# A change to a kernel

A Trainium2 kernel in raw Bass. Each change is traced through the code before it is run; then its result is given, and at the end why.

## The inputs

From the reference program:

~~~python
D_MODEL = 1024
BATCH = 1
SEQ = 256
DEPTH = 1
HEAD_DIM = 64
N_HEADS_MOBA = 8
N_HEADS_RWKV = 8
W_MOBA = N_HEADS_MOBA * HEAD_DIM
W_RWKV = N_HEADS_RWKV * HEAD_DIM
MOBA_BLOCK = 256
MOBA_TOPK = 3
Q_CHUNK = 32
NUM_BUCKETS = 32
MAX_DISTANCE = 1024
D_FF = 2816
DECAY_LORA = 64
AAA_LORA = 64
GATE_LORA = 160
RMS_EPS = 1e-6
GN_EPS = HEAD_DIM * 1e-5
IN_COLS = 3 * W_MOBA + 3 * W_RWKV + 2 * D_MODEL
kernel_name = "hybrid_moba_rwkv7_macaron"
_drawn_inputs = setup_inputs
def setup_inputs(seed: int = 0) -> dict:
    key = jax.random.key(seed)
    ks = iter(jax.random.split(key, 48))
    L, D = DEPTH, D_MODEL
    nrm = lambda shape, s: s * jax.random.normal(next(ks), shape, jnp.float32)
    uni = lambda shape, lo, hi: jax.random.uniform(next(ks), shape, jnp.float32, lo, hi)
    return {
        "x": jax.random.normal(next(ks), (BATCH, SEQ, D), jnp.float32),
        "rel_bias": nrm((NUM_BUCKETS, N_HEADS_MOBA), 0.1),
        "norm_ffn1": 1.0 + nrm((L, D), 0.05),
        "ffn1_gate": _dense(next(ks), (L, D, D_FF), D),
        "ffn1_up": _dense(next(ks), (L, D, D_FF), D),
        "ffn1_down": _dense(next(ks), (L, D_FF, D), D_FF),
        "norm_mix": 1.0 + nrm((L, D), 0.05),
        "w_in": _dense(next(ks), (L, D, IN_COLS), D),
        "mix_rkv": uni((L, 3, W_RWKV), 0.0, 1.0),
        "mix_wag": uni((L, 3, D), 0.0, 1.0),
        "w_lora_a": _dense(next(ks), (L, D, DECAY_LORA), D),
        "w_lora_b": _dense(next(ks), (L, DECAY_LORA, W_RWKV), DECAY_LORA, 0.1),
        "w0": uni((L, W_RWKV), -6.5, -1.5),
        "a_lora_a": _dense(next(ks), (L, D, AAA_LORA), D),
        "a_lora_b": _dense(next(ks), (L, AAA_LORA, W_RWKV), AAA_LORA, 0.1),
        "a0": nrm((L, W_RWKV), 0.1),
        "g_lora_a": _dense(next(ks), (L, D, GATE_LORA), D),
        "g_lora_b": _dense(next(ks), (L, GATE_LORA, W_RWKV), GATE_LORA),
        "k_k": 0.85 + nrm((L, W_RWKV), 0.05),
        "k_a": 1.0 + nrm((L, W_RWKV), 0.05),
        "r_k": nrm((L, N_HEADS_RWKV, HEAD_DIM), 0.1),
        "ln_x_w": 1.0 + nrm((L, W_RWKV), 0.05),
        "ln_x_b": nrm((L, W_RWKV), 0.02),
        "proj_a": _dense(next(ks), (L, W_MOBA, D), W_MOBA),
        "proj_b": _dense(next(ks), (L, W_RWKV, D), W_RWKV),
        "w_out": _dense(next(ks), (L, D, D), D),
        "norm_ffn2": 1.0 + nrm((L, D), 0.05),
        "ffn2_gate": _dense(next(ks), (L, D, D_FF), D),
        "ffn2_up": _dense(next(ks), (L, D, D_FF), D),
        "ffn2_down": _dense(next(ks), (L, D_FF, D), D_FF),
        "norm_final": 1.0 + nrm((D,), 0.05),
    }
def setup_inputs(seed=0):
    import zlib
    import numpy as np
    out = dict(_drawn_inputs(seed))
    spreads = {}
    factors = {'rel_bias': 6.669,
     'w_lora_a': 8.0,
     'w_lora_b': 8.0,
     'a_lora_a': 4.762,
     'a_lora_b': 4.783,
     'a0': 4.563,
     'k_k': 5.559,
     'k_a': 3.994,
     'ln_x_w': 4.118,
     'ln_x_b': 8.0,
     'norm_ffn2': 2.935}
    for name, (base, spread) in spreads.items():
        noise = np.random.default_rng([zlib.crc32(name.encode()), seed]).standard_normal(out[name].shape)
        drawn = base * np.exp(spread * noise) if base else spread * noise
        out[name] = __import__('jax').numpy.asarray(drawn.astype(out[name].dtype))
    for name, factor in factors.items():
        out[name] = (out[name] * factor).astype(out[name].dtype)
    return out
~~~

## The kernel

This version passes the check below. Parts that the changes do not touch are left out, as marked.

~~~python
from contextlib import ExitStack
import concourse.bass as bass
from concourse import mybir
import numpy as np
F32 = mybir.dt.float32
F32R = mybir.dt.float32r
ALU = mybir.AluOpType
ACT = mybir.ActivationFunctionType
P = 128
T = 256
D = 1024
KD = D // P
# ... lines 13 to 15 left out
H = 8
HD = 64
WM = H * HD
HT = WM // P
C = 64
NCH = T // C
# ... lines 22 to 24 left out
GN_EPS = HD * 1e-5
# ... lines 26 to 28 left out
EXP_HALF = float(np.exp(-0.5))
# ... lines 30 to 40 left out
VECS = {}
for _name, _cols in (("norm_ffn1", KD), ("norm_mix", KD), ("norm_ffn2", KD), ("norm_final", KD),
                     ("mix_wag", 3 * KD), ("mix_rkv", 3 * HT), ("w0", HT), ("a0", HT), ("k_k", HT),
# ... lines 44 to 53 stand in the diff
def shape_constants():
# ... lines 55 to 73 stand in the diff
    exact = NB // 2
    large = exact + (np.log(np.maximum(n, exact).astype(np.float32) / np.float32(exact))
                     / np.float32(np.log(MAXD / exact)) * np.float32(NB - exact)).astype(np.int32)
    bucket = np.where(n < exact, n, np.minimum(large, NB - 1))
    c[:NB, C_HOT:C_HOT + 384] = np.arange(NB)[:, None] == bucket[None, :]
    c[:H, C_NEG:C_NEG + 384] = np.where(dist < 0, NEG, 0.0)[None, :]
# ... lines 80 to 91 left out
ab_ready v_ready kc_ready
s_done logits negmax exp_done prob_ready pt_done pt_ready pv_done ya_hi ya_lo
vt_done vt_ready tok_done tok_ready
# ... lines 95 to 101 stand in the diff
def trunk(nc, A, consts, out):
    bias_dram = nc.dram_tensor("bias_rows", (H, 384), F32, kind="Internal").ap()
    with ExitStack() as ctx:
        def sb(name, shape, dt=F32, scope=ctx):
            return scope.enter_context(nc.sbuf_tensor(name, shape, dt))
        sg = {n: ctx.enter_context(nc.semaphore(n)) for n in SIGNALS}
        w_landed = [ctx.enter_context(nc.semaphore(f"w_landed{i}")) for i in range(2)]
        bank = [ctx.enter_context(nc.psum_tensor(f"bank{i}", [P, 512], F32)) for i in range(8)]
# ... lines 110 to 113 left out
        cst = sb("cst", [P, C_ALL])
# ... lines 115 to 118 left out
        bias_sb = sb("bias_sb", [H, 384])
        idle = sb("idle", [P, 2])
        def mat(name):
            return cst[:, CCOL[name]:CCOL[name] + P]
        ident, flip = mat("ident"), mat("flip")
        rstd2 = rstd[:, 0:T].unsqueeze(1).to_broadcast([P, 2, T])
        def v(name, i):
            return vec[:, VECS[name][0] + i:VECS[name][0] + i + 1]
        with ExitStack() as sc:
# ... lines 128 to 137 left out
            rel = sb("rel", [NB, H], scope=sc)
        with ExitStack() as mix:
            def mb(name, shape, dt=F32, scope=mix):
                return sb(name, shape, dt, scope)
# ... lines 142 to 149 left out
            aa = mb("aa", [P, HT, T])
            AR = mb("AR", [P, 2, HT, T])
            kt = mb("kt", [P, HT, T])
# ... lines 153 to 157 left out
            inv_run = dec[:, :, 1:C + 1]
            dpc = one[:, :, 0:C]
            bc, kc = kkn, tmp
            xa0, xa1 = gates[:, 0:KD], gates[:, KD:2 * KD]
            diff = AR[:, :, :, :].rearrange("p a j t -> p (a j) t")
            run_t = run[:, :, 1:C + 1]
            run_before = run[:, :, 0:C]
            run_end = run[:, :, C:C + 1]
            with ExitStack() as sc:
# ... lines 167 to 177 left out
                flat = aa[:].rearrange("p j t -> p (j t)")
# ... lines 179 to 185 left out
                idec = mb("idec", [P, HT * NCH, C + 1], scope=sc)
            with ExitStack() as sc:
                bias_w = mb("bias_w", [P, H, T], scope=sc)
                bias = mb("bias", [P, H, T], scope=sc)
                lg = mb("lg", [P, 2, 3 * P], scope=sc)
                pt = mb("pt", [P, 2, 3 * P], scope=sc)
                stat = mb("stat", [P, H, 8], scope=sc)
            with ExitStack() as sc:
# ... lines 194 to 210 stand in the diff
                pa = mb("pa", [P, 2, 2, T], scope=sc)
                mg = mb("mg", [P, KD, T], scope=sc)
# ... lines 213 to 218 stand in the diff
        gate_w = [A["ffn1_gate"][0].rearrange("(c p) f -> p c f", p=P),
                  A["ffn2_gate"][0].rearrange("(c p) f -> p c f", p=P)]
        up_w = [A["ffn1_up"][0].rearrange("(c p) f -> p c f", p=P),
# ... lines 222 to 230 left out
        def vector_rows(engine, name, signal):
            (at, cols), src = VECS[name], A[name]
            flat = {1: "d -> d", 2: "l d -> (l d)", 3: "l a d -> (l a d)"}[len(src.shape)]
            src = (src if len(src.shape) == 1 else src.rearrange(flat)).rearrange("(c p) -> c p", p=P)
            engine.dma_start(vec_rows[at:at + cols, :], src).then_inc(signal, 16)
        block = ctx.enter_context(nc.Block())
        @block.sync
        def _(sp):
            def load(n, half, slot, src, kts=KD, first=0):
                if not isinstance(n, int) or n >= 2:
                    sp.wait_ge(sg["lo_ready"], n - 1)
                sp.dma_start(raw[slot][:, first:first + kts], src).then_inc(w_landed[slot], 16)
            xs = A["x"][0].rearrange("(j p) d -> p j d", p=P)
            sp.dma_start(cst[:, 0:P], consts[:, 0:P]).then_inc(sg["ident_in"], 16)
# ... lines 245 to 247 left out
            for f, base, down in FFN:
                load(base, base // 2, 0, gate_w[f][:, :, 0:W])
                if f == 0:
                    sp.dma_start(cst[:, P:C_ALL], consts[:, P:C_ALL]).then_inc(sg["const_in"], 16)
# ... lines 252 to 296 left out
        def _(pool):
            def squares(q, signal, first, step, pairs=4):
                for c in range(pairs):
# ... lines 300 to 305 left out
                    else:
# ... lines 307 to 309 left out
                        nc.gpsimd.tensor_tensor(sqsum[:], sqsum[:], sq[:], ALU.add).then_inc(sg["sq_sum"], 1)
# ... lines 311 to 331 left out
            def mixed(which, dst, signal):
# ... lines 333 to 336 left out
                nc.gpsimd.tensor_tensor(dst, dst, h_m[:, :, 1:T + 1], ALU.add).then_inc(signal, 1)
# ... lines 338 to 342 left out
            pool.dma_start(bias_w[:], bass.AP(bias_dram.tensor, 0, [[1, P], [384, H], [1, T]])).then_inc(sg["bias_in"], 16)
# ... lines 344 to 346 left out
        def _(act):
# ... lines 348 to 354 left out
            def rms_root(q, cols=slice(0, T + 2)):
                act.wait_ge(sg["mean_sq"], q + 1)
                nc.scalar.activation(rstd[:, cols], bank[4][:, cols], ACT.Sqrt,
                                     bias=cst[:, C_EPS:C_EPS + 1]).then_inc(sg["rms_ready"], 1)
# ... lines 359 to 463 left out
            for q in range(4):
# ... lines 465 to 467 left out
                arr = (vt, None, bct, kct)[q]
                dst = AX[:, 0, :, 0:HD] if arr is None else arr[:, 0].rearrange("p (h n) -> p h n", n=HD)
                nc.scalar.activation(dst, bank[0][:].rearrange("p (h n) -> p h n", n=HD),
                                     ACT.Copy).then_inc(sg["vt_ready"], 1)
            def norm_square(J):
                ts = slice(J * P, (J + 1) * P)
                act.wait_ge(sg["gdiff"], J + 1)
                nc.scalar.activation(tmp[:, :, ts], yy[:, :, ts], ACT.Square).then_inc(sg["gsq"], 1)
            def norm_root(J):
                act.wait_ge(sg["gvar"], J + 1)
                nc.scalar.activation(gs[:, 0:H], bank[NORM_BANKS[J][1]][:, 0:H], ACT.Sqrt,
                                     bias=cst[:, C_EPS + 1:C_EPS + 2]).then_inc(sg["gstd"], 1)
            for J in range(2):
# ... lines 481 to 487 stand in the diff
                for lev in range(5):
                    if J and lev == 2:
                        norm_root(0)
# ... lines 491 to 497 stand in the diff
                    nc.scalar.activation(AS[:, 4 * g:4 * g + 4], bank[2 + g][:].rearrange("p (h n) -> p h n", n=P),
                                         ACT.Copy).then_inc(sg["as_ready"], 1)
                if J == 0:
                    hi_at(N_PROJ + 1)
                    act.wait_ge(sg["mix_taken"], 20)
                    for i in range(8):
                        gate = gates[:, 2 * i:2 * i + 2]
# ... lines 505 to 512 stand in the diff
                    norm_square(1)
                    norm_root(1)
                act.wait_ge(sg["yb_ready"], J + 1)
                nc.scalar.activation(ybhi[:, :, J * P:(J + 1) * P], kt[:, :, J * P:(J + 1) * P],
                                     ACT.Copy).then_inc(sg["yb_hi"], 1)
# ... lines 518 to 554 left out
        def _(dve):
# ... lines 556 to 644 left out
            nc.vector.tensor_tensor(bias_sb[:], bank[6][0:H, 0:384], cst[0:H, C_NEG:C_NEG + 384],
                                    ALU.add).then_inc(sg["bias_row_sb"], 1)
# ... lines 647 to 653 left out
            def take(c):
                dve.wait_ge(sg["multiplied"], N_RKV + c + 1)
                src = bank[c % 2][:].rearrange("p (m t) -> p m t", m=2)
# ... lines 657 to 663 left out
                else:
                    dst = (rkv[:, 2 * c:2 * c + 2, 1:T + 1] if c < 6 else qk[:, 2 * (c - 6):2 * (c - 6) + 2] if c < 10
# ... lines 666 to 668 left out
            def shift_mix(which, dst, chunk):
                dve.wait_ge(sg["mix_taken"], chunk)
                src = rkv[:, which * HT:(which + 1) * HT]
# ... lines 672 to 679 left out
            def logits(i):
# ... lines 681 to 685 left out
                nc.vector.tensor_tensor(lg[:, i % 2, 0:2 * P], s[:, 0:2 * P], bias[:, i, 0:2 * P],
                                        ALU.add).then_inc(sg["logits"], 1)
                nc.vector.tensor_tensor(lg[:, i % 2, 2 * P:3 * P], s[:, 2 * P:3 * P], bias[:, i, P:2 * P],
                                        ALU.add).then_inc(sg["logits"], 1)
# ... lines 690 to 708 left out
            for c in range(20):
                take(c)
                if 11 <= c < 11 + H:
# ... lines 712 to 714 left out
                if c == 2:
                    dve.wait_ge(sg["h_diff"], 1)
                    for i in range(KD):
                        nc.vector.scalar_tensor_tensor(out=xa1[:, i], in0=diff[:, i], scalar=v("mix_wag", KD + i),
                                                       in1=h_m1[:, i], op0=ALU.mult,
                                                       op1=ALU.add).then_inc(sg["xa_ready"], 1)
# ... lines 721 to 730 left out
                if c == 6:
                    dve.wait_ge(sg["decay_ready"], 2)
                    dve.wait_ge(sg["pads_zero"], 5)
                    link(nc.vector.tensor_tensor_scan(run[:].rearrange("p a b -> p (a b)"),
                                                      dec[:].rearrange("p a b -> p (a b)"),
                                                      one[:].rearrange("p a b -> p (a b)"), 0.0,
                                                      ALU.mult, ALU.add))
                    link(nc.vector.tensor_tensor_scan(dec[:].rearrange("p a b -> p (a b)"),
                                                      idec[:].rearrange("p a b -> p (a b)"),
                                                      one[:].rearrange("p a b -> p (a b)"), 0.0,
                                                      ALU.mult, ALU.add))
                    dve.wait_ge(sg["a_ready"], HT)
                    for j in range(HT):
                        last = nc.vector.tensor_scalar(kt[:, j], aa[:, j], 1.0, v("k_a", j), ALU.subtract, ALU.mult)
                    link(last)
                    link(nc.vector.scalar_tensor_tensor(out=k[:], in0=kt[:], scalar=1.0, in1=k[:],
                                                        op0=ALU.add, op1=ALU.mult))
                if c == 7:
                    nc.vector.tensor_tensor(view(kt), view(k), inv_run, ALU.mult)
# ... lines 750 to 756 stand in the diff
                        last = nc.vector.scalar_tensor_tensor(out=r[:, j], in0=r[:, j], scalar=v("r_k", j), in1=k[:, j],
                                                              op0=ALU.mult, op1=ALU.mult)
                    last.then_inc(sg["rkk_ready"], 1)
                if c == 9:
# ... lines 761 to 763 left out
                    nc.vector.tensor_copy(wide(tmp), ks[:, 16:32].unsqueeze(2).to_broadcast([P, 16, HD]))\
                        .then_inc(sg["kk_inv"], 1)
                    dve.wait_ge(sg["rkk_sum"], 1)
                    nc.vector.tensor_copy(wide(r), bank[6][:, 0:16].unsqueeze(2).to_broadcast([P, 16, HD]))\
# ... lines 768 to 777 left out
                if c == 11:
                    dve.wait_ge(sg["kk_scaled"], 2)
                    link(nc.vector.tensor_tensor(aa[:], kkn[:], aa[:], ALU.mult))
                if c == 12:
                    link(nc.vector.tensor_tensor(view(aa), view(aa), inv_run, ALU.mult))
                    nc.vector.scalar_tensor_tensor(out=AR[:, 0].rearrange("p j (q c) -> p (j q) c", c=C),
                                                   in0=view(kkn), scalar=-1.0, in1=run_before,
                                                   op0=ALU.mult, op1=ALU.mult).then_inc(sg["ab_ready"], 1)
                if c == 13:
                    dve.wait_ge(sg["ab_ready"], 2)
                    nc.vector.tensor_tensor(view(bc), view(aa), run_end.to_broadcast([P, HT * NCH, C]),
                                            ALU.mult).then_inc(sg["kc_ready"], 1)
                    nc.vector.tensor_tensor(view(kc), view(kt), run_end.to_broadcast([P, HT * NCH, C]),
                                            ALU.mult).then_inc(sg["kc_ready"], 1)
                if c == 15:
                    dve.wait_ge(sg["bonus_done"], 2)
                    for j in range(HT):
                        last = nc.vector.tensor_scalar(k[:, j], k[:, j], v("ln_x_b", j), None, ALU.add)
# ... lines 796 to 798 left out
            for q in range(4):
                if q == 1:
                    dve.wait_ge(sg["ya_hi"], 4)
                    nc.vector.tensor_tensor(yalo[:, 3], bank[5][:, 0:T], yahi[:, 3].bitcast(F32),
                                            ALU.subtract).then_inc(sg["ya_lo"], 1)
                dve.wait_ge(sg["vt_done"], 2 * q + 2)
# ... lines 805 to 811 stand in the diff
                nc.vector.tensor_tensor(yy[:, :, ts], yy[:, :, ts],
                                        bank[NORM_BANKS[J][0]][:].rearrange("p (j t) -> p j t", j=HT),
                                        ALU.subtract).then_inc(sg["gdiff"], 1)
            def norm_scale(J):
                dve.wait_ge(sg["gstd"], J + 1)
                link(nc.vector.reciprocal(gs[:, H:2 * H], gs[:, 0:H]))
                nc.vector.tensor_copy(gx[:].rearrange("p j (a n) -> p (j a) n", a=2),
                                      gs[:, H:2 * H].unsqueeze(2).to_broadcast([P, H, HD])).then_inc(sg["gscale"], 1)
            def norm_apply(J):
                ts = slice(J * P, (J + 1) * P)
                dve.wait_ge(sg["gspread"], J + 1)
                link(nc.vector.tensor_tensor(yy[:, :, ts], yy[:, :, ts],
                                             bank[NORM_BANKS[J][0]][:].rearrange("p (j t) -> p j t", j=HT), ALU.mult))
                dve.wait_ge(sg["bonus_done"], 3)
                for j in range(HT):
                    last = nc.vector.scalar_tensor_tensor(out=yy[:, j, ts], in0=yy[:, j, ts], scalar=v("ln_x_w", j),
                                                          in1=k[:, j, ts], op0=ALU.mult, op1=ALU.add)
                link(last)
# ... lines 830 to 854 stand in the diff
                    if J and lev == 3:
                        norm_scale(0)
# ... lines 857 to 869 stand in the diff
                    .then_inc(sg["tok_ready"], 1)
# ... lines 871 to 879 stand in the diff
                for c in range(2):
                    src = bank[6 + c][:].rearrange("p (a j n) -> p a j n", a=2, j=HT)
                    ends = dpc.rearrange("p (j q) n -> p j q n", q=NCH)[:, :, 2 * J + c]
                    nc.vector.tensor_tensor(phi[:, c, 0], src[:, 0], ends, ALU.add)
                    last = nc.vector.tensor_copy(phi[:, c, 1], src[:, 1])
                    if J == 0 and c == 0:
                        nc.vector.tensor_copy(state[:, 1], src[:, 1])
                last.then_inc(sg["phi_ready"], 1)
                dve.wait_ge(sg["phi_ready"], J + 1)
                for c in range(2):
                    q = 2 * J + c
                    if 1 <= q <= 2:
                        dve.wait_ge(sg["st_done"], q)
                        for b in range(2):
                            bs = slice(64 * b, 64 * b + 64)
                            nc.vector.tensor_tensor(state[bs, q + 1], phi[bs, c, 1],
                                                    bank[2 + b][bs, 0:HT * C].rearrange("p (j n) -> p j n", n=C),
                                                    ALU.add).then_inc(sg["st_ready"], 1)
            norm_centre(1)
            norm_scale(1)
            for J in range(2):
                if J:
                    norm_apply(1)
                dve.wait_ge(sg["yb_hi"], J + 1)
                ts = slice(J * P, (J + 1) * P)
                nc.vector.tensor_tensor(yblo[:, :, ts], kt[:, :, ts], ybhi[:, :, ts].bitcast(F32),
                                        ALU.subtract).then_inc(sg["yb_lo"], 1)
# ... lines 907 to 922 left out
            for c in range(4):
# ... lines 924 to 928 left out
                nc.vector.tensor_tensor(mg[:, 2 * c:2 * c + 2], mg[:, 2 * c:2 * c + 2], pa[:, c % 2],
                                        ALU.add).then_inc(sg["merged"], 1)
# ... lines 931 to 939 left out
            for c in range(4):
                dve.wait_ge(sg["multiplied"], N_OUT + c + 1)
                nc.vector.tensor_tensor(x[:, 2 * c:2 * c + 2], x[:, 2 * c:2 * c + 2], bank2(4 + c % 2),
                                        ALU.add).then_inc(sg["x_mix"], 1)
# ... lines 944 to 958 left out
        def _(pe):
            mm = nc.tensor.matmul
            def part(dst, lhsT, rhs, start=False):
                return mm(dst, lhsT, rhs, start=start, stop=True, skip_group_check=True)
# ... lines 963 to 990 left out
            def ffn(f, base, down, q):
# ... lines 992 to 998 left out
                if f == 0:
                    pe.wait_ge(sg["vec_in"], 16 * len(VECS))
                    nc.tensor.transpose(bank[5][:, 0:NVEC], vec_rows[:], ident[0:NVEC, 0:NVEC]).then_inc(sg["vecT"], 1)
# ... lines 1002 to 1032 left out
            nc.tensor.transpose(bank[7][:, 0:KD], vec_rows[0:KD], ident[0:KD, 0:KD]).then_inc(sg["gain1_T"], 1)
# ... lines 1034 to 1091 left out
            for j in range(HT):
                dst = bank[4 + j // 2][:, (j % 2) * T:(j % 2 + 1) * T]
# ... lines 1094 to 1098 left out
            def attend(i):
                if i < H:
                    j, bs = i // 2, slice(64 * (i % 2), 64 * (i % 2) + 64)
# ... lines 1102 to 1109 left out
                if 1 <= i <= H:
# ... lines 1111 to 1117 left out
                    nc.tensor.transpose(b[:, 2 * P:3 * P], lg[:, h % 2, P:2 * P], ident).then_inc(sg["pt_done"], 1)
                if i >= 2:
                    h = i - 2
                    j, bs = h // 2, slice(64 * (h % 2), 64 * (h % 2) + 64)
# ... lines 1122 to 1130 left out
            for c in range(10, 12):
                pe.wait_ge(sg["lo_ready"], N_RKV + c + 1)
                pe.wait_ge(sg["mix_taken"], c - 1)
                for j in range(2):
                    ts = slice(j * P, (j + 1) * P)
                    dst = bank[c % 2][:, j * T:(j + 1) * T]
# ... lines 1137 to 1149 left out
                for q in range(2 * (c - 10), 2 * (c - 10) + 2):
                    last = mm(bank[4 + q % 2][:], flip, bias_w[:, 2 * q:2 * q + 2], start=True, stop=True)
# ... lines 1152 to 1157 left out
            for q in range(4):
                if q == 1:
                    attend(9)
                for J in range(2):
# ... lines 1162 to 1165 left out
                    for j in range(HT):
                        src = (vv[:, j], AR[:, 0, j], bc[:, j], kc[:, j])[q]
                        last = nc.tensor.transpose(bank[J][:, j * P:(j + 1) * P], src[:, J * P:(J + 1) * P], ident)
                    last.then_inc(sg["vt_done"], 1)
            def norm_mean(J):
                pe.wait_ge(sg["y_ready"], 2 * J + 2)
                mm(bank[NORM_BANKS[J][0]][:], mat("head_mean"), yy[:, :, J * P:(J + 1) * P], start=True,
                   stop=True).then_inc(sg["gmean"], 1)
            def norm_var(J):
                pe.wait_ge(sg["gsq"], J + 1)
                for j in range(HT):
                    last = part(bank[NORM_BANKS[J][1]][:, 2 * j:2 * j + 2], tmp[:, j, J * P:(J + 1) * P],
                                mat("head_mean")[:, 0:P:HD], j == 0)
                last.then_inc(sg["gvar"], 1)
            def norm_spread(J):
                pe.wait_ge(sg["gscale"], J + 1)
# ... lines 1182 to 1239 stand in the diff
                        norm_spread(0)
                pe.wait_ge(sg["tok_ready"], 5 + J)
# ... lines 1242 to 1254 stand in the diff
                    for c in range(2):
                        cs = slice(64 * c, 64 * c + 64)
                        part(bank[6 + c][bs, j * C:(j + 1) * C], AS[cs, h, 0:HD], bct[cs, J, hc], j == 0)
                for h in range(H):
                    j, bs, hc = h // 2, slice(64 * (h % 2), 64 * (h % 2) + 64), slice(h * HD, (h + 1) * HD)
                    for c in range(2):
                        cs = slice(64 * c, 64 * c + 64)
                        psi = bank[6 + c][bs, (HT + j) * C:(HT + j + 1) * C]
                        part(psi, bct[cs, J, hc], AS[cs, h, HD:P])
                        last = part(psi, kct[cs, J, hc], vt[cs, J, hc])
# ... lines 1265 to 1277 stand in the diff
                        continue
                    if q >= 2:
                        pe.wait_ge(sg["st_ready"], 2 * (q - 1))
                    if q < NCH - 1:
                        for h in range(H):
                            j, bs = h // 2, slice(64 * (h % 2), 64 * (h % 2) + 64)
                            last = part(bank[2 + h % 2][bs, j * C:(j + 1) * C], phi[bs, c, 0, j], state[bs, q, j],
                                        j == 0)
# ... lines 1286 to 1292 stand in the diff
                if m == 0 and c < 2:
                    pe.wait_ge(sg["lo_ready"], N_PROJ + c + 1)
                if m == 0 and c >= 2:
# ... lines 1296 to 1310 left out
            pe.wait_ge(sg["yb_lo"], 2)
# ... lines 1312 to 1362 left out
~~~

## The check

Each version is built for the chip and then run in the instruction-level simulator with its race detector on. The run must end, and the outputs must be finite and agree with the reference within bounds. A version can fail by a data race, a semaphore race, a deadlock, NaN or inf, wrong values, a read of memory that it has not written, or a refusal by the build. The simulator fills memory that was never written with NaN and refuses most reads of bytes that still belong to an earlier tile. The race detector takes semaphore waits and drains, with what follows from them, as order. Queue order serves between TensorE's matmuls and transposes, except in the row-tile case below; on another engine it does not order a compute instruction's write after an earlier compute instruction's read, whatever the distance. It also counts as data races, when nothing orders them, two engines on one PSUM bank and 32-partition quadrant, reads included; two matmuls from different row tiles of one tiling mode into one bank and quadrant; and two Pool instructions in which different Q7 cores both read or both write the same 16 partitions, the cores being counted from each operand's start partition. A wait on an engine's compute instruction covers its earlier compute instructions. Most reads of SBUF or PSUM bytes last written under another tensor's name are refused, padding included.

## Change 1, to the kernel above

~~~diff
--- before.py
+++ after.py
@@ -44,10 +44,11 @@
                      ("k_a", HT), ("r_k", HT), ("ln_x_w", HT), ("ln_x_b", HT)):
     VECS[_name] = (sum(c for _, c in VECS.values()), _cols)
 NVEC = sum(c for _, c in VECS.values())
-CONSTS = ("ident", "flip", "mean_d", "head_sum", "head_mean", "low_a", "low_r", "g2", "lev2", "lev4",
-          "lev8", "lev16", "lev32")
+CONSTS = ("ident", "flip", "mean_d", "head_sum", "head_mean")
+MASKS = ("eye", "low_a", "low_r", "g2", "lev2", "lev4", "lev8", "lev16", "lev32")
 CCOL = {name: i * P for i, name in enumerate(CONSTS)}
-C_SUI, C_EPS = len(CONSTS) * P, len(CONSTS) * P + HD
+MCOL = {name: len(CONSTS) * P + i * C for i, name in enumerate(MASKS)}
+C_EPS = len(CONSTS) * P + len(MASKS) * C
 C_HOT = C_EPS + 2
 C_NEG = C_HOT + 384
 C_ALL = C_NEG + 384
@@ -55,19 +56,21 @@
     c = np.zeros((P, C_ALL), np.float32)
     i = np.arange(P)[:, None]
     j = np.arange(P)[None, :]
-    same = i // C == j // C
     eye = i == j
     mats = {
         "ident": eye, "flip": i + j == P - 1, "mean_d": np.full((P, P), 1.0 / D),
         "head_sum": i // HD == j // HD, "head_mean": (i // HD == j // HD) / HD,
-        "low_a": same & (i < j), "low_r": same & (i <= j),
-        "g2": eye | ((i // 2 == j // 2) & (i < j)),
+    }
+    t, s = i % C, np.arange(C)[None, :]
+    masks = {
+        "eye": t == s, "low_a": t < s, "low_r": t <= s, "g2": (t == s) | ((t // 2 == s // 2) & (t < s)),
     }
     for b in (2, 4, 8, 16, 32):
-        mats[f"lev{b}"] = eye | ((i // (2 * b) == j // (2 * b)) & (i // b % 2 == 1) & (j // b % 2 == 0))
+        masks[f"lev{b}"] = (t == s) | ((t // (2 * b) == s // (2 * b)) & (t // b % 2 == 1) & (s // b % 2 == 0))
+    for name, m in masks.items():
+        c[:, MCOL[name]:MCOL[name] + C] = m
     for name, m in mats.items():
         c[:, CCOL[name]:CCOL[name] + P] = m
-    c[:, C_SUI:C_SUI + HD] = i % HD == np.arange(HD)[None, :]
     c[:, C_EPS], c[:, C_EPS + 1] = RMS_EPS, GN_EPS
     dist = T - 1 - np.arange(384)
     n = np.maximum(dist, 0)
@@ -95,7 +98,7 @@
 pair_done pair_ready n_ready g2_ready t2_done
 u_done iu_ready tt_done level_done t2_ready inv_ready invT_ready
 x1_done as_done as_ready rh_done rh_ready phi_done phi_ready st_done st_ready
-y_done y_ready gmean gdiff gsq gvar gstd gscale gspread yb_ready yb_hi yb_lo
+y_part y_done y_ready gmean gdiff gsq gvar gstd gscale gspread yb_ready yb_hi yb_lo
 proj_a pa_hi pa_lo merged m_hi m_lo x_mix
 final_T final_copied final_copied_act out_stored
 """.split()
@@ -194,17 +197,17 @@
                 vt = mb("vt", [P, 2, WM], scope=sc)
                 bct = mb("bct", [P, 2, WM], scope=sc)
                 kct = mb("kct", [P, 2, WM], scope=sc)
-                NR = mb("NR", [P, H, 2, P], scope=sc)
-                KK = mb("KK", [P, H, 2, P], scope=sc)
-                G = mb("G", [P, H, P], scope=sc)
-                TT = mb("TT", [P, H, P], scope=sc)
-                IU = mb("IU", [P, H, P], scope=sc)
+                NR = mb("NR", [P, H, 2, C], scope=sc)
+                KK = mb("KK", [P, H, 2, C], scope=sc)
+                G = mb("G", [P, H, C], scope=sc)
+                TT = mb("TT", [P, H, C], scope=sc)
+                IU = mb("IU", [P, H, C], scope=sc)
+                AS = mb("AS", [P, H, P], scope=sc)
                 phi = mb("phi", [P, 2, 2, HT, C], scope=sc)
                 state = mb("state", [P, NCH, HT, C], scope=sc)
                 AX = mb("AX", [P, 2, H, P], scope=sc)
                 gs = mb("gs", [P, 2 * H], scope=sc)
                 gx = mb("gx", [P, HT, P], scope=sc)
-                AS = IU
             with ExitStack() as sc:
                 ybhi = mb("ybhi", [P, HT, T], F32R, scope=sc)
                 yblo = mb("yblo", [P, HT, T], F32R, scope=sc)
@@ -213,6 +216,8 @@
                 mhi = mb("mhi", [P, KD, T], F32R, scope=sc)
                 mlo = mb("mlo", [P, KD, T], F32R, scope=sc)
         h_m1 = h_m[:, :, 1:T + 1]
+        HALVES = (slice(0, C), slice(C, P))
+        stacked = lambda b: b[:, 0:4 * C].rearrange("p (h n) -> p h n", n=C)
         NORM_BANKS = ((0, 1), (4, 5))
         FINAL = ((0, 1), (5, 6))
         yy = r
@@ -481,7 +486,7 @@
                 for g in range(2):
                     hs = slice(4 * g, 4 * g + 4)
                     act.wait_ge(sg["t2_done"], 2 * J + g + 1)
-                    nc.scalar.activation(TT[:, hs], bank[6 + g][:].rearrange("p (h n) -> p h n", n=P),
+                    nc.scalar.activation(TT[:, hs], stacked(bank[6 + g]),
                                          ACT.Copy).then_inc(sg["t2_ready"], 1)
                 if J:
                     norm_square(0)
@@ -491,7 +496,7 @@
                     for g in range(2):
                         hs = slice(4 * g, 4 * g + 4)
                         act.wait_ge(sg["level_done"], J * 10 + lev * 2 + g + 1)
-                        nc.scalar.activation(G[:, hs], bank[6 + g][:].rearrange("p (h n) -> p h n", n=P),
+                        nc.scalar.activation(G[:, hs], stacked(bank[6 + g]),
                                              ACT.Copy).then_inc(sg["invT_ready"], 1)
                 for g in range(2):
                     act.wait_ge(sg["as_done"], 2 * J + g + 1)
@@ -505,8 +510,7 @@
                         nc.scalar.activation(gate, gate, ACT.Sigmoid).then_inc(sg["gate_sigmoid"], 1)
                 act.wait_ge(sg["y_done"], J + 1)
                 for b in range(2):
-                    nc.scalar.activation(yy[64 * b:64 * b + 64, :, J * P:(J + 1) * P],
-                                         bank[b][64 * b:64 * b + 64, :].rearrange("p (j t) -> p j t", t=P),
+                    nc.scalar.activation(yy[:, :, J * P + b * C:J * P + (b + 1) * C], stacked(bank[b]),
                                          ACT.Copy).then_inc(sg["y_ready"], 1)
             for J in range(2):
                 if J:
@@ -750,7 +754,7 @@
                     dve.wait_ge(sg["xg_ready"], KD + 1)
                     link(nc.vector.tensor_tensor(AR[:, 1].rearrange("p j (q c) -> p (j q) c", c=C), view(r), run_t,
                                                  ALU.mult))
-                    nc.vector.tensor_tensor(dpc, cst[:, C_SUI:C_SUI + C].unsqueeze(1).to_broadcast([P, HT * NCH, C]),
+                    nc.vector.tensor_tensor(dpc, cst[:, MCOL["eye"]:MCOL["eye"] + C].unsqueeze(1).to_broadcast([P, HT * NCH, C]),
                                             run_end.to_broadcast([P, HT * NCH, C]), ALU.mult).then_inc(sg["ab_ready"], 1)
                 if c == 8:
                     for j in range(HT):
@@ -805,7 +809,6 @@
                 arr = (vt, None, bct, kct)[q]
                 dst = AX[:, 1, :, 0:HD] if arr is None else arr[:, 1].rearrange("p (h n) -> p h n", n=HD)
                 nc.vector.tensor_copy(dst, bank[1][:].rearrange("p (h n) -> p h n", n=HD)).then_inc(sg["tok_ready"], 1)
-            eye4 = ident.unsqueeze(1).to_broadcast([P, 4, P])
             def norm_centre(J):
                 ts = slice(J * P, (J + 1) * P)
                 dve.wait_ge(sg["gmean"], J + 1)
@@ -830,25 +833,26 @@
                 dve.wait_ge(sg["g_ready"], 2)
                 nc.vector.tensor_tensor(kt[:, :, ts], yy[:, :, ts], gg[:, :, ts], ALU.mult).then_inc(sg["yb_ready"], 1)
             for J in range(2):
-                def mask(name, n):
-                    return mat(name).unsqueeze(1).to_broadcast([P, n, P])
-                for q in range(8):
-                    dve.wait_ge(sg["pair_done"], 8 * J + q + 1)
-                    par, pos, dst = q % 2, q // 2 % 2, (NR, KK)[q // 4]
-                    heads = dst[:, 4 * pos + par:4 * pos + par + 3:2]
-                    src = bank[2 + q % 4][:].rearrange("p (h a t) -> p h a t", h=2, a=2)
-                    nc.vector.tensor_tensor(heads[:, :, 0], src[:, :, 0], mask("low_a", 2), ALU.mult)
-                    nc.vector.tensor_tensor(heads[:, :, 1], src[:, :, 1], mask("low_r", 2),
+                def mask(name):
+                    return cst[:, MCOL[name]:MCOL[name] + C].unsqueeze(1).to_broadcast([P, 4, C])
+                for q in range(4):
+                    dve.wait_ge(sg["pair_done"], 2 * J + q // 2 + 1)
+                    dst = (NR, KK)[q // 2][:, q % 2:H:2]
+                    src = bank[2 + q][:].rearrange("p (h a t) -> p h a t", h=4, a=2)
+                    nc.vector.tensor_tensor(dst[:, :, 0], src[:, :, 0], mask("low_a"), ALU.mult)
+                    nc.vector.tensor_tensor(dst[:, :, 1], src[:, :, 1], mask("low_r"),
                                             ALU.mult).then_inc(sg["pair_ready"], 1)
-                    if q == 3:
-                        dve.wait_ge(sg["pair_ready"], 8 * J + 4)
+                    if q == 1:
                         for g in range(2):
                             hs = slice(4 * g, 4 * g + 4)
-                            nc.vector.tensor_tensor(NR[:, hs, 0], NR[:, hs, 0], eye4, ALU.add).then_inc(sg["n_ready"], 1)
+                            dve.wait_ge(sg["pair_ready"], 4 * J + 2)
+                            nc.vector.tensor_tensor(NR[:, hs, 0], NR[:, hs, 0], mask("eye"), ALU.add)\
+                                .then_inc(sg["n_ready"], 1)
                         for g in range(2):
                             hs = slice(4 * g, 4 * g + 4)
                             dve.wait_ge(sg["n_ready"], 2 * J + g + 1)
-                            nc.vector.tensor_tensor(G[:, hs], NR[:, hs, 0], mask("g2", 4), ALU.mult).then_inc(sg["g2_ready"], 1)
+                            nc.vector.tensor_tensor(G[:, hs], NR[:, hs, 0], mask("g2"), ALU.mult)\
+                                .then_inc(sg["g2_ready"], 1)
                 if J:
                     norm_centre(0)
                 for lev in range(5):
@@ -857,13 +861,13 @@
                     for g in range(2):
                         hs = slice(4 * g, 4 * g + 4)
                         dve.wait_ge(sg["u_done"], J * 10 + lev * 2 + g + 1)
-                        nc.vector.tensor_tensor(IU[:, hs], bank[4 + g][:].rearrange("p (h n) -> p h n", n=P),
-                                                mask(f"lev{2 << lev}", 4), ALU.mult).then_inc(sg["iu_ready"], 1)
+                        nc.vector.tensor_tensor(IU[:, hs], stacked(bank[4 + g]), mask(f"lev{2 << lev}"),
+                                                ALU.mult).then_inc(sg["iu_ready"], 1)
                     if lev < 4:
                         for g in range(2):
                             hs = slice(4 * g, 4 * g + 4)
                             dve.wait_ge(sg["tt_done"], J * 8 + lev * 2 + g + 1)
-                            nc.vector.tensor_copy(TT[:, hs], bank[2 + g][:].rearrange("p (h n) -> p h n", n=P))\
+                            nc.vector.tensor_copy(TT[:, hs], stacked(bank[2 + g]))\
                                 .then_inc(sg["inv_ready"], 1)
                 dve.wait_ge(sg["x1_done"], J + 1)
                 nc.vector.tensor_copy(AX[:, J, :, HD:P], bank[2][:].rearrange("p (h n) -> p h n", n=HD))\
@@ -871,9 +875,10 @@
                 if J:
                     norm_apply(0)
                 dve.wait_ge(sg["rh_done"], J + 1)
-                rs = AR[:, 1, :, J * P:(J + 1) * P]
-                nc.vector.tensor_tensor(rs, bank[5][:].rearrange("p (j t) -> p j t", t=P), rs, ALU.add)\
-                    .then_inc(sg["rh_ready"], 1)
+                for c in range(2):
+                    rs = AR[:, 1, :, J * P + c * C:J * P + (c + 1) * C]
+                    last = nc.vector.tensor_tensor(rs, stacked(bank[4 + c]), rs, ALU.add)
+                last.then_inc(sg["rh_ready"], 1)
                 if J == 0:
                     lo(N_PROJ + 1, 1)
                 dve.wait_ge(sg["phi_done"], J + 1)
@@ -1182,58 +1187,60 @@
                 for j in range(HT):
                     last = nc.tensor.transpose(bank[NORM_BANKS[J][0]][:, j * P:(j + 1) * P], gx[:, j], ident)
                 last.then_inc(sg["gspread"], 1)
+            CROSSED = ((0, 0), (1, 1), (0, 1), (1, 0))
+            def blocks(dst, lhsT, rhs, g):
+                for i in range(4):
+                    for cs in HALVES:
+                        last = part(dst[cs, i * C:(i + 1) * C], lhsT[cs, 4 * g + i], rhs[cs, 4 * g + i], i == 0)
+                return last
+            def turned(dst, src, g):
+                for i in range(4):
+                    for cs in HALVES:
+                        last = part(dst[cs, i * C:(i + 1) * C], src[cs, 4 * g + i],
+                                    cst[cs, MCOL["eye"]:MCOL["eye"] + C], i == 0)
+                return last
             pe.wait_ge(sg["ya_lo"], HT)
             for J in range(2):
                 sl = slice(J * P, (J + 1) * P)
                 pe.wait_ge(sg["ab_ready"], 2)
                 if J:
                     pe.wait_ge(sg["st_ready"], 2)
-                for q in range(8):
-                    par, pos = q % 2, q // 2 % 2
-                    bs = slice(64 * par, 64 * par + 64)
-                    if q >= 4:
-                        pe.wait_ge(sg["pair_ready"], 8 * J + q - 3)
-                    for t in range(2):
-                        j = 2 * pos + t
-                        last = part(bank[2 + q % 4][:, t * 2 * P:(t + 1) * 2 * P], (aa, kt)[q // 4][bs, j, sl],
-                                    AR[bs, :, j, sl], t == 0)
+                for w in range(2):
+                    for j in range(HT):
+                        for par, c in CROSSED:
+                            hb = HALVES[par]
+                            ts = slice(J * P + c * C, J * P + (c + 1) * C)
+                            last = part(bank[2 + 2 * w + par][HALVES[c], j * P:(j + 1) * P], (aa, kt)[w][hb, j, ts],
+                                        AR[hb, :, j, ts], j == 0)
                     last.then_inc(sg["pair_done"], 1)
                 for g in range(2):
                     pe.wait_ge(sg["g2_ready"], 2 * J + g + 1)
-                    for i in range(4):
-                        last = nc.tensor.transpose(bank[6 + g][:, i * P:(i + 1) * P], G[:, 4 * g + i], ident)
-                    last.then_inc(sg["t2_done"], 1)
+                    turned(bank[6 + g], G, g).then_inc(sg["t2_done"], 1)
                 if J:
                     norm_mean(0)
                 for lev in range(5):
                     for g in range(2):
                         if lev == 0:
                             pe.wait_ge(sg["t2_ready"], 2 * J + g + 1)
-                            pe.wait_ge(sg["pair_ready"], 8 * J + 7 + g)
+                            pe.wait_ge(sg["pair_ready"], 4 * J + 4)
                         else:
                             pe.wait_ge(sg["inv_ready"], 8 * J + 2 * (lev - 1) + g + 1)
-                            for i in range(4):
-                                last = nc.tensor.transpose(bank[6 + g][:, i * P:(i + 1) * P], TT[:, 4 * g + i], ident)
-                            last.then_inc(sg["level_done"], 1)
-                        for i in range(4):
-                            last = part(bank[4 + g][:, i * P:(i + 1) * P], NR[:, 4 * g + i, 0], TT[:, 4 * g + i],
-                                        i == 0)
-                        last.then_inc(sg["u_done"], 1)
+                            turned(bank[6 + g], TT, g).then_inc(sg["level_done"], 1)
+                        blocks(bank[4 + g], NR[:, :, 0], TT, g).then_inc(sg["u_done"], 1)
                     if lev == 4:
                         for h in range(H):
-                            last = part(bank[2][:, h * HD:(h + 1) * HD], KK[:, h, 0], vt[:, J, h * HD:(h + 1) * HD], h == 0)
+                            for cs in HALVES:
+                                last = part(bank[2][cs, h * HD:(h + 1) * HD], KK[cs, h, 0],
+                                            vt[cs, J, h * HD:(h + 1) * HD], h == 0)
                         last.then_inc(sg["x1_done"], 1)
                     for g in range(2):
                         pe.wait_ge(sg["iu_ready"], 10 * J + 2 * lev + g + 1)
                         if lev:
                             pe.wait_ge(sg["invT_ready"], 10 * J + 2 * (lev - 1) + g + 1)
-                        for i in range(4):
-                            h = 4 * g + i
-                            if lev < 4:
-                                last = part(bank[2 + g][:, i * P:(i + 1) * P], G[:, h], IU[:, h], i == 0)
-                            else:
-                                last = part(bank[6 + g][:, i * P:(i + 1) * P], IU[:, h], G[:, h], i == 0)
-                        last.then_inc(sg["tt_done"] if lev < 4 else sg["level_done"], 1)
+                        if lev < 4:
+                            blocks(bank[2 + g], G, IU, g).then_inc(sg["tt_done"], 1)
+                        else:
+                            blocks(bank[6 + g], IU, G, g).then_inc(sg["level_done"], 1)
                     if J and lev == 0:
                         norm_var(0)
                     if J and lev == 3:
@@ -1242,13 +1249,17 @@
                 for g in range(2):
                     pe.wait_ge(sg["invT_ready"], 10 * J + 8 + g + 1)
                     for i in range(4):
-                        last = part(bank[2 + g][:, i * P:(i + 1) * P], G[:, 4 * g + i], AX[:, J, 4 * g + i], i == 0)
+                        for cs in HALVES:
+                            last = part(bank[2 + g][cs, i * P:(i + 1) * P], G[cs, 4 * g + i], AX[cs, J, 4 * g + i],
+                                        i == 0)
                     last.then_inc(sg["as_done"], 1)
-                for h in range(H):
-                    if h % 4 == 0:
-                        pe.wait_ge(sg["as_ready"], 2 * J + h // 4 + 1)
-                    j, bs = h // 2, slice(64 * (h % 2), 64 * (h % 2) + 64)
-                    last = part(bank[5][bs, j * P:(j + 1) * P], AS[:, h, 0:HD], NR[:, h, 1], j == 0)
+                for j in range(HT):
+                    if j % 2 == 0:
+                        pe.wait_ge(sg["as_ready"], 2 * J + j // 2 + 1)
+                    for par, c in CROSSED:
+                        h, cs = 2 * j + par, HALVES[c]
+                        last = part(bank[4 + c][HALVES[par], j * C:(j + 1) * C], AS[cs, h, 0:HD],
+                                    NR[cs, h, 1], j == 0)
                 last.then_inc(sg["rh_done"], 1)
                 for h in range(H):
                     j, bs, hc = h // 2, slice(64 * (h % 2), 64 * (h % 2) + 64), slice(h * HD, (h + 1) * HD)
@@ -1265,13 +1276,19 @@
                 last.then_inc(sg["phi_done"], 1)
                 if J:
                     pe.wait_ge(sg["yb_ready"], 1)
-                for h in range(H):
-                    j, bs, hc = h // 2, slice(64 * (h % 2), 64 * (h % 2) + 64), slice(h * HD, (h + 1) * HD)
-                    dst = bank[h % 2][bs, j * P:(j + 1) * P]
-                    part(dst, AS[:, h, HD:P], NR[:, h, 1], j == 0)
-                    part(dst, vt[:, J, hc], KK[:, h, 1])
+                for j in range(HT):
+                    for t in range(2):
+                        for par, c in CROSSED:
+                            h, cs = 2 * j + par, HALVES[c]
+                            dst = bank[c][HALVES[par], j * C:(j + 1) * C]
+                            if t == 0:
+                                last = part(dst, AS[cs, h, HD:P], NR[cs, h, 1], j == 0)
+                            else:
+                                last = part(dst, vt[cs, J, h * HD:(h + 1) * HD], KK[cs, h, 1])
+                last.then_inc(sg["y_part"], 1)
                 pe.wait_ge(sg["phi_ready"], J + 1)
                 pe.wait_ge(sg["rh_ready"], J + 1)
+                pe.wait_ge(sg["y_part"], J + 1)
                 for c in range(2):
                     q = 2 * J + c
                     if q == 0:
@@ -1286,7 +1303,7 @@
                         last.then_inc(sg["st_done"], 1)
                     for h in range(H):
                         j, bs = h // 2, slice(64 * (h % 2), 64 * (h % 2) + 64)
-                        last = part(bank[h % 2][bs, j * P + c * C:j * P + (c + 1) * C], state[bs, q, j],
+                        last = part(bank[c][bs, j * C:(j + 1) * C], state[bs, q, j],
                                     AR[bs, 1, j, q * C:(q + 1) * C])
                 last.then_inc(sg["y_done"], 1)
             def proj_a(c, m):
~~~

### Trace

1. Hunks in order.
   - Constants: eight 128-wide mask matrices and the 64-wide `C_SUI` block become nine 64-wide `MASKS` at `MCOL`.
   - `shape_constants`: masks are filled over `t = i % C`, `s`.
   - `SIGNALS`: `y_part` is added.
   - SBUF: `NR`, `KK`, `G`, `TT`, `IU` halve. `AS` becomes its own tensor.
   - `HALVES` and `stacked` are added.
   - ACT: copies of `TT`, `G` and `yy` read through `stacked`.
   - DVE: `dpc` takes `eye`. The pair masks run 4 trips instead of 8. `IU`, `TT` and the rh add change shape.
   - PE: transposes, levels, x1, as, rh and part one of y become 64-row matmuls; the pair matmuls were 64-row already and now write 64 partitions each.

2. Constants. `C_EPS` = 5·128 + 9·64 = 1216, and later offsets derive from it. Each mask is [128,64] and repeats per half. The old `lev` masks joined only rows and columns in the same 2b block with 2b ≤ 64, so the old matrices were block diagonal; modulo 64 each block is unchanged. `eye` equals the old `C_SUI` pattern. The other `mat` names in printed code, `ident`, `flip`, `head_mean`, remain.

3. SBUF layout. The five arrays go from 28 KiB to 14 including `AS`: 4+4+2+2+2 = 14, and `AS` adds 4, so 18 KiB. This shrinks, so space is no question. The overlay moves, though: `NR` 12-16K, `KK` 16-20K, `G` to `IU` 20-26K, `AS` 26-30K, `phi` to 34K, `state` to 38K, `AX` to 46K, then `gs`, `gx`. The attention scope ends near 22K (8+8+3+3 and `stat`), so `NR`, `KK`, `G` and `TT` cover `bias`, `lg`, `pt` and `stat`. Their first writes follow `pair_done`, which PE gives after `pe.wait_ge(sg["ya_lo"], HT)`, behind all of attention. The last scope ends at 8+4+8+16 = 36K; `gx` at 46K stays clear while `norm_scale(1)` runs. `mhi`/`mlo` cover `AS`, `phi` and `state` after the last `y_done`. The first mix scope's sizes are largely left out, so `AX` over it cannot be checked; its printed member `idec` is read at c == 6, long before q = 1.

4. Pair stage: do two row tiles meet in a bank and quadrant? The output is `bank[2 + 2 * w + par][HALVES[c], ...]` and the operands start at `HALVES[par]`. Row tile 0 goes only to banks 2 and 4, row tile 1 only to 3 and 5. At j=0 each of the four crossings starts its own bank and half; j=1..3 use columns 128j on. Each is [64,128] from rhs [64,2,64], ending at 512. Distinct.

5. Removed PE waits `pair_ready 8J+q-3`: those guarded bank reuse, and now w=0 has banks 2,3 and w=1 has 4,5. For J=1, earlier contents of 2,3 are read before `st_ready` 2, and those of 4,5 before `rh_ready` 1. PE waits on both.

6. DVE side. Waits for q=0..3 are 1,1,2,2, then 3,3,4,4; PE gives two per J. `[:, q % 2:H:2]` picks heads 2j+par, and src `h=4, a=2` has t=64, matching. At q==1 two increments per J are present, so `4 * J + 2` is met, with both parities written. `g2` waits for each `n_ready`. The J=1 rewrites of `NR`, `KK` and `G` follow `pair_done` 3, which covers every J=0 PE read. Same-engine DVE reads of `NR` also fall behind that chain through `g2_ready`.

7. `turned`: lhsT [64,64] against `eye` on the same partitions gives the block's transpose at the same half. Operand half and output half agree, so tile 0 stays in quadrants 0-1 and tile 1 in 2-3. `start` is set at i==0 for both halves, clearing different quadrants as the Trainium skill's PSUM page states for zero regions.

8. Levels. Bank 4's upper half was written by row tile 0 in pairs and is now written by row tile 1. Does only queue order separate them? No: `pe.wait_ge(sg["pair_ready"], 4 * J + 4)` follows DVE reading all four banks. Banks 2,3 come later still. u at lev 1..4 follows `iu_ready`. `level_done` is 2 for each of lev 1..4 plus 2 at the end, totalling 10 per J, matching ACT's index. `IU` as lhsT last keeps the old product order. Bank 6,7 rewrites follow `invT_ready` or `t2_ready`.

9. x1 and as: both write `cs` from `cs`. x1 enters bank 2 after `inv_ready` for lev 3; as enters it after `tok_ready` 5+J. `KK` is complete at `pair_ready` 4J+4. `AS` is no longer `IU`; every read of it follows ACT's write with `as_ready`, and J=1's write waits for `as_done` 3, after J=0's last read.

10. rh: `bank[4 + c][HALVES[par], ...]` from tile c. Previous writes to bank 4's upper half came from tile 1; `iu_ready` for lev 4 was waited on before. Waits at j=0 and j=2 are 2J+1 and 2J+2, covering heads 0-3 and 4-7. DVE adds chunk c from bank 4+c as [128,4,64] into the matching `AR` columns. `rh_ready` sits on the second add and covers the first.

11. phi: bank 6+c is fed only by tile c. Before it, those banks held `level_done` results, read by ACT before `invT_ready`.

12. y. Part one sends tile c to `bank[c][HALVES[par]]`; the state product sends tile par to `bank[c][bs]`. For par ≠ c these are different row tiles in one bank and quadrant, where queue order does not serve. The line `pe.wait_ge(sg["y_part"], J + 1)` sits between them, and its increment is on the last part-one matmul, so all earlier ones are complete. Values run 1, 2, with one increment per J before the wait, so no hang. Bits stay set, so the state product adds. q=0 has none, as with zero initial state.

13. Who last held banks 0,1? J=0: ACT's and DVE's token copies, covered by `as_ready` and `tok_ready` 5. J=1: `norm_mean(0)` waits `y_ready` 2, norm reads end before `yb_ready` 1, and bank 1 is read by `norm_root(0)` before that.

14. ACT copy: bank b columns 0:256 as [128,4,64] go to `yy` tokens J·128 + 64b. That matches output partition par·64+dim and column j·64+t. Two increments keep the `2 * J + 2` wait valid. `norm_mean(1)` uses bank 4, after `rh_ready` 2.

15. No fault was found. The riskiest new access is the state product entering `bank[c]` from another row tile, closed by the `y_part` wait; the next is the moved overlay with the partly unseen first scope. The forecast is that the version passes.

Verdict before the run: it passes the check (chance of passing: 88 in 100).

### Result

The version passed the check.

## Why change 1 passed

A near version failed with a data race:

~~~text
PsumBankConflict: PSUM bank conflict (core 0): PE WRITE(bank2) and the earlier PE WRITE(bank2) both use PSUM bank 2, partitions 64-95, and nothing orders them: the earlier instruction is PE instruction #2749 and engine PE is only synchronized with PE instructions through #2739. PSUM collision: two Tensor Engine matmuls from different row tiles (stationary operands at SBUF partitions 64 and 0, tiling mode 64x64) write the same PSUM bank quadrant (partitions 64-127 and 64-127) without ordering. The PE array runs different row tiles of one tiling mode concurrently; on trn2 this is NRT error 1004 (PSUM_COLLISION) at 4 or more fp32 columns per matmul and silently wrong sums at 1-2 columns.
[cut]
~~~

From that version to this one (the hunks that bear on the fault; 4 others are left out):

~~~diff
--- before.py
+++ after.py
@@ -99,5 +99,5 @@
 u_done iu_ready tt_done level_done t2_ready inv_ready invT_ready
 x1_done as_done as_ready rh_done rh_ready phi_done phi_ready st_done st_ready
-y_done y_ready gmean gdiff gsq gvar gstd gscale gspread yb_ready yb_hi yb_lo
+y_part y_done y_ready gmean gdiff gsq gvar gstd gscale gspread yb_ready yb_hi yb_lo
 proj_a pa_hi pa_lo merged m_hi m_lo x_mix
 final_T final_copied final_copied_act out_stored
@@ -838,6 +837,6 @@
                     return cst[:, MCOL[name]:MCOL[name] + C].unsqueeze(1).to_broadcast([P, 4, C])
                 for q in range(4):
-                    dve.wait_ge(sg["pair_done"], 4 * J + q + 1)
-                    dst = (NR, KK)[q // 2][:, 4 * (q % 2):4 * (q % 2) + 4]
+                    dve.wait_ge(sg["pair_done"], 2 * J + q // 2 + 1)
+                    dst = (NR, KK)[q // 2][:, q % 2:H:2]
                     src = bank[2 + q][:].rearrange("p (h a t) -> p h a t", h=4, a=2)
                     nc.vector.tensor_tensor(dst[:, :, 0], src[:, :, 0], mask("low_a"), ALU.mult)
@@ -1206,12 +1206,11 @@
                 if J:
                     pe.wait_ge(sg["st_ready"], 2)
-                for q in range(4):
-                    g = q % 2
-                    for j in (2 * g, 2 * g + 1):
+                for w in range(2):
+                    for j in range(HT):
                         for par, c in CROSSED:
-                            i, hb = 2 * (j - 2 * g) + par, HALVES[par]
+                            hb = HALVES[par]
                             ts = slice(J * P + c * C, J * P + (c + 1) * C)
-                            last = part(bank[2 + q][HALVES[c], i * P:(i + 1) * P], (aa, kt)[q // 2][hb, j, ts],
-                                        AR[hb, :, j, ts], j == 2 * g and par == c)
+                            last = part(bank[2 + 2 * w + par][HALVES[c], j * P:(j + 1) * P], (aa, kt)[w][hb, j, ts],
+                                        AR[hb, :, j, ts], j == 0)
                     last.then_inc(sg["pair_done"], 1)
                 for g in range(2):
@@ -1260,6 +1259,6 @@
                     for par, c in CROSSED:
                         h, cs = 2 * j + par, HALVES[c]
-                        last = part(bank[5][HALVES[par], j * P + c * C:j * P + (c + 1) * C], AS[cs, h, 0:HD],
-                                    NR[cs, h, 1], j == 0 and par == c)
+                        last = part(bank[4 + c][HALVES[par], j * C:(j + 1) * C], AS[cs, h, 0:HD],
+                                    NR[cs, h, 1], j == 0)
                 last.then_inc(sg["rh_done"], 1)
                 for h in range(H):
@@ -1282,11 +1281,13 @@
                         for par, c in CROSSED:
                             h, cs = 2 * j + par, HALVES[c]
-                            dst = bank[par][HALVES[par], j * P + c * C:j * P + (c + 1) * C]
+                            dst = bank[c][HALVES[par], j * C:(j + 1) * C]
                             if t == 0:
-                                part(dst, AS[cs, h, HD:P], NR[cs, h, 1], j == 0 and par == c)
+                                last = part(dst, AS[cs, h, HD:P], NR[cs, h, 1], j == 0)
                             else:
-                                part(dst, vt[cs, J, h * HD:(h + 1) * HD], KK[cs, h, 1])
+                                last = part(dst, vt[cs, J, h * HD:(h + 1) * HD], KK[cs, h, 1])
+                last.then_inc(sg["y_part"], 1)
                 pe.wait_ge(sg["phi_ready"], J + 1)
                 pe.wait_ge(sg["rh_ready"], J + 1)
+                pe.wait_ge(sg["y_part"], J + 1)
                 for c in range(2):
                     q = 2 * J + c
@@ -1303,5 +1304,5 @@
                     for h in range(H):
                         j, bs = h // 2, slice(64 * (h % 2), 64 * (h % 2) + 64)
-                        last = part(bank[h % 2][bs, j * P + c * C:j * P + (c + 1) * C], state[bs, q, j],
+                        last = part(bank[c][bs, j * C:(j + 1) * C], state[bs, q, j],
                                     AR[bs, 1, j, q * C:(q + 1) * C])
                 last.then_inc(sg["y_done"], 1)
~~~

The riskiest place is where crossed 64-row matmuls share PSUM. A head's parity sets its input partitions and the chunk sets its output half, or the reverse. Two row tiles can therefore aim at one bank and quadrant, where, as the check and the Trainium skill's PSUM page state, queue order is not enough.

The pair stage is kept right by `bank[2 + 2 * w + par][HALVES[c], j * P:(j + 1) * P]`: row tile 0 writes only banks 2 and 4, row tile 1 only 3 and 5.

The near version wrote `bank[2 + q][HALVES[c], i * P:(i + 1) * P]` with both `par` values inside one `q`. Crossings (1,1) and then (0,1) reach bank 2, partitions 64-127, from SBUF partitions 64 and 0, as the message says. That is likely the reported pair; the message quotes no source line.

The near version also mixed tiles in `bank[5][HALVES[par], ...]` and `bank[par][HALVES[par], ...]`. Now `bank[4 + c]` and `bank[c]` give each row tile its own bank. One crossing remains: the state product enters `bank[c][bs]` from tile `par`, after `pe.wait_ge(sg["y_part"], J + 1)`. No run shows the kernel without that wait (not run).

On a chip. No chip run of this version is shown, and a pass in the simulator leaves that open.

The trace in hindsight. The forecast was right. Steps 4 and 12 decided it: the pair stage's bank per row tile, and the `y_part` wait before the one place where tiles still cross. Steps 8 and 10 close the changes of tile from pairs to levels and from levels to rh with `pair_ready` and `iu_ready`.

Step 3 is false in "from 28 KiB to 14 including `AS`": the five arrays take 14 KiB without `AS` and 18 KiB with it, as the same step then adds. The layout and the conclusion stand.

Step 3 also left open the first mix scope under `AX`, whose sizes are left out; the simulator pass settles that for this check only.

To carry over. When 128-row matmuls are split into 64-row blocks, list for each PSUM bank and quadrant the start partition of every stationary operand writing it. Where two row tiles meet, look for separate banks or quadrants, or a semaphore wait or an explicit drain that covers the earlier matmuls.
